# A change to a kernel

A Trainium2 kernel in Tile for eight cores. Each change is traced through the code before it is run; then its result is given, and at the end why.

## The reference

~~~python
import jax, jax.numpy as jnp
from jax import lax
import numpy as np
D_MODEL = 1024
BATCH = 1
SEQ = 2048
DEPTH = 1
CHUNK = 64
N_MIXERS = 3
N_HEADS = 16
HEAD_DIM = D_MODEL // N_HEADS
Q_BLOCK = 128
SG_CHUNK = 128
SG_WIDTH = D_MODEL
SG_GROUPS = 8
SG_GROUP_DIM = SG_WIDTH // SG_GROUPS
CONV_WIDTH = 31
D_FF = 4 * D_MODEL
N_A = (DEPTH + 2) // N_MIXERS
N_B = (DEPTH + 1) // N_MIXERS
N_C = DEPTH // N_MIXERS
EPS = 1e-6
kernel_name = "chunk_causal_hybrid_fox_gmlp_conformer"
def rms_norm(x, g):
    xf = x.astype(jnp.float32)
    y = xf * lax.rsqrt(jnp.mean(xf * xf, axis=-1, keepdims=True) + EPS)
    return (y * g.astype(jnp.float32)).astype(x.dtype)
def layer_norm(x, g, b):
    xf = x.astype(jnp.float32)
    mu = jnp.mean(xf, axis=-1, keepdims=True)
    xc = xf - mu
    y = xc * lax.rsqrt(jnp.mean(xc * xc, axis=-1, keepdims=True) + EPS)
    return (y * g.astype(jnp.float32) + b.astype(jnp.float32)).astype(x.dtype)
def fox_mixer(h, w_in, b_f, q_g, k_g, w_out):
    B, S, D = h.shape
    proj = h @ w_in
    q, k, v, f_pre = jnp.split(proj, [D, 2 * D, 3 * D], axis=-1)
    q = rms_norm(q.reshape(B, S, N_HEADS, HEAD_DIM), q_g)
    k = rms_norm(k.reshape(B, S, N_HEADS, HEAD_DIM), k_g)
    v = v.reshape(B, S, N_HEADS, HEAD_DIM)
    log_f = jax.nn.log_sigmoid(f_pre.astype(jnp.float32) + b_f.astype(jnp.float32))
    F = jnp.cumsum(log_f, axis=1).transpose(0, 2, 1)
    nb = S // Q_BLOCK
    qb = q.reshape(B, nb, Q_BLOCK, N_HEADS, HEAD_DIM).swapaxes(0, 1)
    Fq = F.reshape(B, N_HEADS, nb, Q_BLOCK).transpose(2, 0, 1, 3)
    k_pos = jnp.arange(S)
    scale = HEAD_DIM ** -0.5
    def block(args):
        q_i, F_i, b_i = args
        logits = (jnp.einsum('bqhd,bkhd->bhqk', q_i, k).astype(jnp.float32) * scale
                  + (F_i[..., :, None] - F[..., None, :]))
        q_pos = b_i * Q_BLOCK + jnp.arange(Q_BLOCK)
        logits = jnp.where(k_pos[None, :] <= q_pos[:, None], logits, -jnp.inf)
        p = jax.nn.softmax(logits, axis=-1).astype(v.dtype)
        return jnp.einsum('bhqk,bkhd->bqhd', p, v)
    o = lax.map(block, (qb, Fq, jnp.arange(nb)))
    o = o.swapaxes(0, 1).reshape(B, S, D)
    return o @ w_out
def gmlp_mixer(h, w_in, ln_g, ln_b, w_s, b_s, w_out):
    B, S, _ = h.shape
    uv = jax.nn.gelu(h @ w_in)
    u, v = jnp.split(uv, 2, axis=-1)
    v = layer_norm(v, ln_g, ln_b)
    v = v.reshape(B, S // SG_CHUNK, SG_CHUNK, SG_GROUPS, SG_GROUP_DIM)
    cid = jnp.arange(SG_CHUNK) // CHUNK
    mask = cid[None, :] <= cid[:, None]
    ws = jnp.where(mask[None], w_s, jnp.zeros_like(w_s))
    v = jnp.einsum('gts,bnsgc->bntgc', ws, v) + b_s.T[:, :, None]
    v = v.reshape(B, S, SG_WIDTH)
    return (u * v) @ w_out
def conv_mixer(h, w_pw1, b_pw1, w_dw, b_dw, ln_g, ln_b, w_pw2, b_pw2):
    D = h.shape[-1]
    y = jax.nn.glu(h @ w_pw1 + b_pw1, axis=-1)
    y = lax.conv_general_dilated(y, w_dw[:, None, :], window_strides=(1,),
                                 padding=[(CONV_WIDTH - 1, 0)],
                                 dimension_numbers=('NWC', 'WIO', 'NWC'),
                                 feature_group_count=D) + b_dw
    y = jax.nn.silu(layer_norm(y, ln_g, ln_b))
    return y @ w_pw2 + b_pw2
def setup_float32(seed: int = 0) -> dict:
    key = jax.random.key(0)
    ks = iter(jax.random.split(key, 40))
    D = D_MODEL
    def nrm(shape, scale):
        return jax.random.normal(next(ks), shape, jnp.float32) * scale
    def gain(shape):
        return 1.0 + nrm(shape, 0.05)
    return {
        "x": nrm((BATCH, SEQ, D), 1.0),
        "c": nrm((BATCH, D), 1.0),
        "norm_mix": gain((DEPTH, D)),
        "norm_mlp": gain((DEPTH, D)),
        "w_ada": nrm((DEPTH, D, 6 * D), 0.5 * D ** -0.5),
        "b_ada": nrm((DEPTH, 6 * D), 0.02),
        "w_mlp_in": nrm((DEPTH, D, D_FF), D ** -0.5),
        "w_mlp_out": nrm((DEPTH, D_FF, D), D_FF ** -0.5),
        "fox_w_in": nrm((N_A, D, 3 * D + N_HEADS), D ** -0.5),
        "fox_b_f": jax.random.uniform(next(ks), (N_A, N_HEADS), jnp.float32, 1.0, 6.0),
        "fox_q_norm": gain((N_A, HEAD_DIM)),
        "fox_k_norm": gain((N_A, HEAD_DIM)),
        "fox_w_out": nrm((N_A, D, D), D ** -0.5),
        "sg_w_in": nrm((N_B, D, 2 * SG_WIDTH), D ** -0.5),
        "sg_ln_g": gain((N_B, SG_WIDTH)),
        "sg_ln_b": nrm((N_B, SG_WIDTH), 0.02),
        "sg_w_s": nrm((N_B, SG_GROUPS, SG_CHUNK, SG_CHUNK), 0.5 * SG_CHUNK ** -0.5),
        "sg_b_s": 1.0 + nrm((N_B, SG_GROUPS, SG_CHUNK), 0.02),
        "sg_w_out": nrm((N_B, SG_WIDTH, D), SG_WIDTH ** -0.5),
        "cv_w_pw1": nrm((N_C, D, 2 * D), D ** -0.5),
        "cv_b_pw1": nrm((N_C, 2 * D), 0.02),
        "cv_w_dw": nrm((N_C, CONV_WIDTH, D), CONV_WIDTH ** -0.5),
        "cv_b_dw": nrm((N_C, D), 0.02),
        "cv_ln_g": gain((N_C, D)),
        "cv_ln_b": nrm((N_C, D), 0.02),
        "cv_w_pw2": nrm((N_C, D, D), D ** -0.5),
        "cv_b_pw2": nrm((N_C, D), 0.02),
    }
def reference_float32(x, c, norm_mix, norm_mlp, w_ada, b_ada, w_mlp_in, w_mlp_out,
              fox_w_in, fox_b_f, fox_q_norm, fox_k_norm, fox_w_out,
              sg_w_in, sg_ln_g, sg_ln_b, sg_w_s, sg_b_s, sg_w_out,
              cv_w_pw1, cv_b_pw1, cv_w_dw, cv_b_dw, cv_ln_g, cv_ln_b, cv_w_pw2, cv_b_pw2):
    c_act = jax.nn.silu(c)
    for i in range(DEPTH):
        kind = i % N_MIXERS
        j = i // N_MIXERS
        mod = c_act @ w_ada[i] + b_ada[i]
        sh_m, sc_m, g_m, sh_f, sc_f, g_f = [m[:, None, :] for m in jnp.split(mod, 6, axis=-1)]
        h = rms_norm(x, norm_mix[i]) * (1 + sc_m) + sh_m
        if kind == 0:
            y = fox_mixer(h, fox_w_in[j], fox_b_f[j], fox_q_norm[j], fox_k_norm[j], fox_w_out[j])
        elif kind == 1:
            y = gmlp_mixer(h, sg_w_in[j], sg_ln_g[j], sg_ln_b[j], sg_w_s[j], sg_b_s[j], sg_w_out[j])
        else:
            y = conv_mixer(h, cv_w_pw1[j], cv_b_pw1[j], cv_w_dw[j], cv_b_dw[j],
                           cv_ln_g[j], cv_ln_b[j], cv_w_pw2[j], cv_b_pw2[j])
        x = x + g_m * y
        h = rms_norm(x, norm_mlp[i]) * (1 + sc_f) + sh_f
        x = x + g_f * (jnp.square(jax.nn.relu(h @ w_mlp_in[i])) @ w_mlp_out[i])
    return x
_drawn_inputs = setup_float32
def setup_float32(seed=0):
    import zlib
    import numpy as np
    out = dict(_drawn_inputs(seed))
    spreads = {}
    factors = {'norm_mix': 7.907, 'fox_q_norm': 8.0, 'fox_k_norm': 8.0, 'norm_mlp': 6.373}
    for name, (base, spread) in spreads.items():
        noise = np.random.default_rng([zlib.crc32(name.encode()), seed]).standard_normal(out[name].shape)
        drawn = base * np.exp(spread * noise) if base else spread * noise
        out[name] = __import__('jax').numpy.asarray(drawn.astype(out[name].dtype))
    for name, factor in factors.items():
        out[name] = (out[name] * factor).astype(out[name].dtype)
    return out
def setup_inputs():
    return {k: jnp.asarray(v).astype(jnp.bfloat16) for k, v in setup_float32(0).items()}
def reference(**inputs):
    out = reference_float32(**{k: v.astype(jnp.float32) for k, v in inputs.items()})
    return jax.tree.map(lambda v: v.astype(jnp.bfloat16), out)
~~~

## The kernel

This version passes the check below.

~~~python
from collections import deque
from contextlib import ExitStack
from concourse import bass, mybir
FP32 = mybir.dt.float32
BF16 = mybir.dt.bfloat16
FP16 = mybir.dt.float16
ACT = mybir.ActivationFunctionType
ALU = mybir.AluOpType
AX = mybir.AxisListType
D = 1024
S = 2048
NT = 16
KT = 8
FF = 4096
EPS = 1e-6
NEG = -1.0e30
FS = 64.0
LA = 3
WA = 6
SB = 6
GROUPS = [list(range(8))]
def input_shard_spec():
    return {}
def kernel(tc, ins, outs):
    nc = tc.nc
    out = outs[0]
    pid = nc.partition_id()
    x = ins["x"][0]
    es = ExitStack()
    with es:
        psum = es.enter_context(tc.psum_pool(name="psum", bufs=1))
        dram = es.enter_context(tc.tile_pool(name="dram", bufs=1, space=bass.MemoryType.DRAM))
        const = es.enter_context(tc.sbuf_pool(name="const", bufs=1))
        def slot(dtype, shape):
            return psum.tile([128] + shape, dtype, name="small", tag="s", bufs=SB)
        att_cm = tc.sbuf_pool(name="att", bufs=1, side="right")
        att = att_cm.__enter__()
        win_p = es.enter_context(tc.sbuf_pool(name="win", bufs=1))
        early_cm = tc.sbuf_pool(name="early", bufs=1)
        early = early_cm.__enter__()
        nc.scalar.add_instruction(mybir.InstLoadActFuncSet(name=nc.get_next_instruction_name(), act_func_set_id=6,
                                                           engine=mybir.EngineType.Activation))
        vrA = early.tile([16, 128], BF16, name="vrA")
        vrB = early.tile([12, 128], BF16, name="vrB")
        vrC = early.tile([2, 128], BF16, name="vrC")
        vrD = early.tile([2, 128], BF16, name="vrD")
        bada = ins["b_ada"][0].rearrange("(r p) -> r p", p=128)
        wada_v = ins["w_ada"][0].rearrange("(k p) n -> p k n", p=128)
        wpre = ins["fox_w_in"][0].rearrange("(k p) n -> p k n", p=128)
        xo = [const.tile([128, D], BF16, name=f"xo{w}") for w in range(2)]
        wadaE = early.tile([128, KT, 256], BF16, name="wadaE")
        wadaL = early.tile([128, KT, 512], BF16, name="wadaL")
        wst = [early.tile([128, KT, n], BF16, name=f"wst{i}") for i, n in enumerate((128, 128, 128, 2))]
        bfb = early.tile([128, 2], BF16, name="bfb")
        def load_w(i):
            n = (128, 128, 128, 2)[i]
            nc.sync.dma_start(out=wst[i][:], in_=wpre[:, :, bass.ds(pid * n + i * 1024, n)])
        nc.sync.dma_start(out=vrA[0:8, :], in_=ins["c"][0].rearrange("(k p) -> k p", p=128))
        nc.scalar.dma_start(out=vrA[8:16, :], in_=ins["norm_mix"][0].rearrange("(k p) -> k p", p=128))
        nc.sync.dma_start(out=xo[0][:], in_=x[0:1024, :].rearrange("(g r) d -> g r d", g=2)[:, bass.ds(pid * 64, 64), :])
        nc.sync.dma_start(out=wadaE[:], in_=wada_v[:, :, bass.ds(pid * 256, 256)])
        nc.scalar.dma_start(out=vrC[:], in_=bada[bass.ds(pid * 2, 2), :])
        load_w(0)
        load_w(1)
        for i, nm in enumerate(("fox_q_norm", "fox_k_norm")):
            nc.scalar.dma_start(out=vrD[i:i + 1, :].rearrange("p (a d) -> p a d", a=2),
                                in_=ins[nm][0:1, :].unsqueeze(1).to_broadcast([1, 2, 64]))
        nc.sync.dma_start(out=bfb[:], in_=ins["fox_b_f"][0:1, bass.ds(pid * 2, 2)].to_broadcast([128, 2]))
        START = {mybir.EngineType.PE, mybir.EngineType.DVE, mybir.EngineType.Activation, mybir.EngineType.Pool}
        with tc.manual_schedule(engines=START):
            wz = const.tile([128, 512], BF16, name="wz")
            nc.vector.memset(wz[:], 0.0)
            ident = const.tile([128, 128], BF16, name="ident")
            nc.gpsimd.memset(ident[:], 1.0)
            nc.gpsimd.affine_select(out=ident[:], in_=ident[:], pattern=[[-1, 128]], compare_op=ALU.is_equal,
                                    fill=0.0, base=0, channel_multiplier=1)
            epsb = const.tile([128, 1], FP32, name="epsb")
            nc.vector.memset(epsb[:], EPS)
            oneb = const.tile([128, 1], FP32, name="oneb")
            nc.vector.memset(oneb[:], 1.0)
            onesb = const.tile([128, 128], BF16, name="onesb")
            nc.vector.memset(onesb[:], 1.0)
            gqk = const.tile([128, 1], FP32, name="gqk")
            heads1 = const.tile([128, 128], BF16, name="heads1")
            nc.vector.memset(heads1[:], 0.0)
            nc.vector.memset(heads1[0:64, 0:64], 1.0 / 64)
            nc.vector.memset(heads1[64:128, 64:128], 1.0 / 64)
            msl = []
            for i in range(6):
                a = att.tile([128, 128], FP16, name=f"msl{i}")
                nc.vector.memset(a[:], 0.0)
                nc.vector.memset(a[:].rearrange("p (b c) -> p b c", b=4)[:, 2:4, 0:2], FS)
                msl.append(a)
            ident16 = const.tile([128, 128], FP16, name="ident16")
            nc.vector.tensor_copy(ident16[:], ident[:])
            carry = [early.tile([128, 2, 2], FP16, name=f"carry{g}") for g in range(4)]
            lfsum = const.tile([128, 2], FP32, name="lfsum")
            nc.vector.memset(lfsum[:], 0.0)
            kT = att.tile([128, 2, S], FP16, name="kT")
            qT = att.tile([128, 2, S], FP16, name="qT")
            fsl = []
            for i in range(2):
                a = early.tile([128, 4, 128], FP16, name=f"fsl{i}")
                nc.gpsimd.memset(a[:], 0.0)
                nc.gpsimd.memset(a[:].rearrange("p a (b c) -> p (a b) c", b=4)[:, :, 2:4], FS)
                fsl.append(a)
            mask1 = const.tile([128, 512], BF16, name="mask1")
            nc.gpsimd.memset(mask1[:], 0.0)
            nc.gpsimd.affine_select(out=mask1[:, 384:512], in_=mask1[:, 384:512], pattern=[[-1, 128]], compare_op=ALU.is_ge,
                                    fill=NEG, base=0, channel_multiplier=1)
            mask2 = const.tile([128, 128], BF16, name="mask2")
            nc.gpsimd.memset(mask2[:], 0.0)
            nc.gpsimd.affine_select(out=mask2[:], in_=mask2[:], pattern=[[1, 128]], compare_op=ALU.is_ge,
                                    fill=NEG, base=0, channel_multiplier=-1)
            utri = const.tile([128, 128], BF16, name="utri")
            nc.gpsimd.memset(utri[:], 1.0)
            nc.gpsimd.affine_select(out=utri[:], in_=utri[:], pattern=[[1, 128]], compare_op=ALU.is_ge,
                                    fill=0.0, base=0, channel_multiplier=-1)
            def pad(g):
                ts = slice(g * 512, g * 512 + 512)
                nc.gpsimd.memset(kT[64:128, :, ts], 0.0)
                nc.gpsimd.memset(qT[64:128, :, ts], 0.0)
                nc.gpsimd.memset(qT[64:66, :, ts], FS)
            ph1_cm = tc.sbuf_pool(name="ph1", bufs=1)
            ph1 = ph1_cm.__enter__()
            xall0_t = const.tile([128, 8192], FP16, name="xall0", tag="big", bufs=1)
            xall0 = [xall0_t[:, a:b].rearrange("p (r n) -> p r n", r=8) for a, b in ((0, 2048), (2048, 4096), (4096, 8192))]
            xall1 = [ph1.tile([128, 8, 512], FP16, name=f"xall1{i}") for i in range(2)]
            def warm(n):
                for i in range(n):
                    nc.tensor.matmul(pwm[:], lhsT=wz[:, 0:128], rhs=wz[:], start=True, stop=True, skip_group_check=True)
            def rstd(dst, src, junk):
                nc.scalar.activation(junk, src, ACT.Square, accum_out=dst)
                nc.scalar.activation(dst, dst, ACT.Ln, scale=1.0 / D, bias=epsb[:])
                nc.scalar.activation(dst, dst, ACT.Exp, scale=-0.5)
            xs0 = [early.tile([128, KT, 64], FP16, name=f"xs0{i}") for i in range(2)]
            xs1 = [early.tile([128, 4, 128], FP16, name=f"xs1{i}") for i in range(2)]
            rx = [early.tile([128, 1], FP32, name=f"rx{w}") for w in range(2)]
            xh = [early.tile([128, D], FP16, name=f"xh{w}") for w in range(2)]
            def scale_x(w, c0=0, c1=D):
                nc.vector.tensor_scalar(out=xh[w][:, c0:c1], in0=xo[w][:, c0:c1], scalar1=rx[w][:], scalar2=None, op0=ALU.mult)
            def own_x(w, px=None, ks=range(KT)):
                if px is None:
                    px = psum.tile([128, KT, 128], FP16, name="px", tag="s", bufs=SB)
                for k in ks:
                    nc.tensor.transpose(px[:, k, :], xh[w][:, k * 128:(k + 1) * 128], ident16[:])
                return px
            def send(cc, every, mine, i):
                return cc.remote_dma_broadcast_einops(every, mine, remote_sem=cc.sems[i], repeat="R p f -> S p R f")
            pwm = psum.tile([128, 512], FP32, name="pwm", tag="pv", bufs=1)
            warm(8)
            ps_v = slot(BF16, [16])
            nc.tensor.transpose(ps_v[:], vrA[:], ident[0:16, 0:16])
            vc = early.tile([128, 16], FP32, name="vc")
            nc.vector.tensor_copy(vc[:], ps_v[:])
            ex = early.tile([128, 8], FP32, name="ex")
            nc.scalar.activation(ex[:], vc[:, 0:8], ACT.Exp, scale=-1.0)
            nc.vector.tensor_scalar(out=ex[:], in0=ex[:], scalar1=1.0, scalar2=None, op0=ALU.add)
            nc.vector.reciprocal(ex[:], ex[:])
            cact = early.tile([128, 8], BF16, name="cact")
            nc.vector.tensor_mul(cact[:], vc[:, 0:8], ex[:])
            def mod_pe(wada, n):
                pm = slot(FP32, [8])
                for s in range(n):
                    for k in range(KT):
                        nc.tensor.matmul(pm[:, s:s + 1], lhsT=wada[:, k, s * 128:(s + 1) * 128], rhs=cact[:, k:k + 1],
                                         start=(k == 0), stop=(k == KT - 1), skip_group_check=True)
                return pm
            def mod_mine(pm, n, badd, name):
                mine = early.tile([128, n], FP32, name=name + "_m")
                nc.vector.tensor_add(mine[:], pm[:, 0:n], badd)
                return mine, early.tile([128, 8, n], FP32, name=name + "_e")
            pn = slot(BF16, [2])
            nc.tensor.transpose(pn[:], vrC[:], ident[0:2, 0:2])
            vd = early.tile([128, 4], FP32, name="vd")
            nc.vector.tensor_copy(vd[:, 0:2], pn[:])
            warm(4)
            rstd(rx[0][:], xo[0][:], xh[0][:])
            mpe = mod_pe(wadaE, 2)
            scale_x(0, 0, D // 2)
            px0 = own_x(0, None, range(4))
            mineE, everyE = mod_mine(mpe, 2, vd[:, 0:2], "modE")
            scale_x(0, D // 2, D)
            nc.vector.tensor_copy(xs0[0][:, 0:4], px0[:, 0:4, 0:64])
            own_x(0, px0, range(4, 8))
            pn2 = slot(BF16, [2])
            nc.tensor.transpose(pn2[:], vrD[:], ident[0:2, 0:2])
            nc.scalar.copy(xs0[0][:, 4:8], px0[:, 4:8, 0:64])
            nc.vector.tensor_copy(xs0[1][:], px0[:, :, 64:128])
            nc.vector.tensor_copy(vd[:, 2:4], pn2[:])
            warm(3)
            gmix = early.tile([128, 8], FP32, name="gmix")
            shm = early.tile([128, 8], BF16, name="shm")
            wqk = [early.tile([128, KT, 128], FP16, name=f"wqk{i}") for i in range(2)]
            wvf = early.tile([128, KT, 130], FP16, name="wvf")
            bias = const.tile([128, 8], FP32, name="bias")
            def bias_mm(cs):
                pb = slot(FP32, [8])
                for c in cs:
                    for k in range(KT):
                        if c < 3:
                            nc.tensor.matmul(pb[:, c:c + 1], lhsT=wst[c][:, k, :], rhs=shm[:, k:k + 1],
                                             start=(k == 0), stop=(k == KT - 1), skip_group_check=True)
                        else:
                            nc.tensor.matmul(pb[:, 4:6], lhsT=shm[:, k:k + 1].to_broadcast([128, 128]), rhs=wst[3][:, k, :],
                                             start=(k == 0), stop=(k == KT - 1), skip_group_check=True)
                return pb
            def wq_scale():
                modE = everyE[:].rearrange("p r s -> p (r s)")
                nc.vector.scalar_tensor_tensor(out=gmix[:], in0=modE[:, 8:16], scalar=1.0, in1=vc[:, 8:16], op0=ALU.add, op1=ALU.mult)
                nc.vector.tensor_copy(shm[:], modE[:, 0:8])
                for k in range(KT):
                    nc.vector.tensor_scalar(out=wqk[0][:, k, :], in0=wst[0][:, k, :], scalar1=gmix[:, k:k + 1], scalar2=None, op0=ALU.mult)
                    nc.scalar.activation(wqk[1][:, k, :], wst[1][:, k, :], ACT.Copy, scale=gmix[:, k:k + 1])
                pb = bias_mm((0, 1))
                warm(2)
                nc.vector.tensor_copy(bias[:, 0:2], pb[:, 0:2])
                nc.vector.scalar_tensor_tensor(out=gqk[:], in0=vd[:, 2:3], scalar=0.125, in1=vd[:, 3:4],
                                               op0=ALU.mult, op1=ALU.mult)
                nc.vector.tensor_mul(bias[:, 3:4], bias[:, 0:1], gqk[:])
            with tc.collective(replica_groups=GROUPS, shared_outs=[everyE[:]] + xall0, sems=4) as cc:
                inc = [send(cc, everyE[:], mineE[:], 0)]
                for i in range(2):
                    inc.append(send(cc, xall0[i], xs0[0][:, 4 * i:4 * i + 4].rearrange("p k n -> p (k n)"), 1 + i))
                nc.gpsimd.tensor_copy(wst[3][0:1, 0, 0:1], xs0[0][0:1, 4, 0:1])
                nc.gpsimd.tensor_copy(wst[2][0:1, 0, 0:1], xs0[0][0:1, 4, 0:1])
                nc.gpsimd.tensor_copy(xo[1][0:1, 0:1], xs0[0][0:1, 4, 0:1])
                cc.wait_inc(cc.sems[0], inc[0], acquire=[everyE[:]])
                load_w(3)
                load_w(2)
                nc.sync.dma_start(out=xo[1][:], in_=x[bass.ds(pid * 128 + 1024, 128), :])
                wq_scale()
                pad(0)
                inc.append(send(cc, xall0[2], xs0[1][:].rearrange("p k n -> p (k n)"), 3))
                for i in range(3):
                    cc.wait_inc(cc.sems[1 + i], inc[1 + i], acquire=[xall0[i]])
            nc.sync.dma_start(out=vrB[0:8, :], in_=ins["norm_mlp"][0].rearrange("(k p) -> k p", p=128))
            nc.sync.dma_start(out=vrB[8:12, :], in_=bada[bass.ds(pid * 4 + 16, 4), :])
            def wvf_scale():
                for k in range(KT):
                    nc.vector.tensor_scalar(out=wvf[:, k, 0:128], in0=wst[2][:, k, :], scalar1=gmix[:, k:k + 1],
                                            scalar2=None, op0=ALU.mult)
                nc.vector.tensor_tensor(out=wvf[:, :, 128:130], in0=wst[3][:], in1=gmix[:].unsqueeze(2).to_broadcast([128, 8, 2]),
                                        op=ALU.mult)
            def bias_vz():
                pb = bias_mm((2, 3))
                nc.vector.tensor_copy(bias[:, 2:3], pb[:, 2:3])
                nc.vector.tensor_add(bias[:, 4:6], pb[:, 4:6], bfb[:])
        gm_b = const.tile([128, D], BF16, name="gm_b")
        gf_b = const.tile([128, D], BF16, name="gf_b")
        shf = const.tile([128, 8], FP32, name="shf")
        gmlp = const.tile([128, 8], FP32, name="gmlp")
        def late_mod():
            pn = slot(BF16, [12])
            nc.tensor.transpose(pn[:], vrB[:], ident[0:12, 0:12])
            vb = early.tile([128, 12], FP32, name="vb")
            nc.vector.tensor_copy(vb[:], pn[:])
            mine, every = mod_mine(mod_pe(wadaL, 4), 4, vb[:, 8:12], "modL")
            with tc.collective(replica_groups=GROUPS, shared_outs=[every[:]], sems=1) as cc:
                inc = cc.remote_dma_broadcast_einops(every[:], mine[:], remote_sem=cc.sems[0], repeat="R p f -> S p R f")
                bulk(mine[0:1, 0:1].unsqueeze(1))
                cc.wait_inc(cc.sems[0], inc, acquire=[every[:]])
            return every[:].rearrange("p r s -> p (r s)"), vb
        def late_mod_use(modL, vb):
            nc.vector.tensor_copy(shf[:], modL[:, 8:16])
            nc.vector.scalar_tensor_tensor(out=gmlp[:], in0=modL[:, 16:24], scalar=1.0, in1=vb[:, 0:8], op0=ALU.add, op1=ALU.mult)
            gc = early.tile([128, 32], BF16, name="gc")
            nc.vector.tensor_copy(gc[:], modL)
            grow = dram.tile([32, 128], BF16, name="grow")
            with nc.allow_non_contiguous_dma(reason="small"):
                nc.sync.dma_start(out=grow[:].rearrange("c p -> p c"), in_=gc[:])
            for dst, o in ((gm_b, 0), (gf_b, 24)):
                nc.sync.dma_start(out=dst[:], in_=grow[o:o + 8, :].rearrange("c p -> (c p)").unsqueeze(0).to_broadcast([128, D]))
        vaug = att.tile([128, NT, 2, 65], BF16, name="vaug")
        nc.gpsimd.memset(vaug[:, :, :, 64:65], 1.0)
        osend = [const.tile([128, 8, 128], BF16, name=f"osend{w}") for w in range(2)]
        orecv = [const.tile([128, 8, 128], BF16, name=f"orecv{w}") for w in range(2)]
        gt = {}
        pqk, sqs, qs, rs, vz = {}, {}, {}, {}, {}
        def xk(g, k):
            if g == 0:
                return xall0[k // 4][:, :, k % 4 * 64:k % 4 * 64 + 64]
            if g == 1:
                return xall0[2][:, :, k * 64:k * 64 + 64]
            r0 = g % 2 * 4
            return xall1[k // 4][:, r0:r0 + 4, k % 4 * 128:k % 4 * 128 + 128]
        def qk_mm(g, c, ks=range(KT)):
            if 0 in ks:
                pqk[g, c] = psum.tile([128, 512], FP32, name="pq", tag="s", bufs=SB)
            n = 8 if g < 2 else 4
            for k in ks:
                nc.tensor.matmul(pqk[g, c][:].rearrange("p (r n) -> p r n", r=n), lhsT=wqk[c][:, k, :], rhs=xk(g, k),
                                 start=(k == 0), stop=(k == KT - 1))
        def qk_sq(g, c):
            sqs[g, c] = ph1.tile([128, 512], BF16, name="sq", tag="sq", bufs=2)
            nc.scalar.activation(sqs[g, c][:], pqk[g, c][:], ACT.Square, bias=bias[:, c:c + 1])
            if c == 0 or g > 0:
                qs[g, c] = ph1.tile([128, 512], FP32, name="qs", tag="qs", bufs=3)
                if c == 0 and g < 2:
                    nc.scalar.activation(qs[g, 0][:], pqk[g, 0][:], ACT.Identity, scale=gqk[:], bias=bias[:, 3:4])
                elif c == 0:
                    nc.vector.tensor_scalar(out=qs[g, 0][:], in0=pqk[g, 0][:], scalar1=gqk[:], scalar2=bias[:, 3:4],
                                            op0=ALU.mult, op1=ALU.add)
                elif g < 2:
                    nc.scalar.activation(qs[g, 1][:], pqk[g, 1][:], ACT.Identity, bias=bias[:, 1:2])
                else:
                    nc.vector.tensor_scalar(out=qs[g, 1][:], in0=pqk[g, 1][:], scalar1=bias[:, 1:2], scalar2=None, op0=ALU.add)
        def qk_sum(g, c):
            ps = psum.tile([128, 512], FP32, name="ps", tag="s", bufs=SB)
            nc.tensor.matmul(ps[:], lhsT=heads1[:], rhs=sqs[g, c][:], start=True, stop=True)
            r = ph1.tile([128, 512], FP32, name="r", tag="r", bufs=2)
            nc.scalar.activation(r[:], ps[:], ACT.Ln, bias=epsb[:])
            nc.scalar.activation(r[:], r[:], ACT.Exp, scale=-0.5)
            def out():
                for h in range(2):
                    p = slice(h * 64, h * 64 + 64)
                    ts = slice(g * 512, g * 512 + 512)
                    if c == 0 or g > 0:
                        e = nc.vector if g == 0 else nc.gpsimd
                        dst = qT if c == 0 else kT
                        e.tensor_tensor(out=dst[0:64, h, ts], in0=qs[g, c][p], in1=r[p], op=ALU.mult)
                    else:
                        nc.vector.scalar_tensor_tensor(out=kT[0:64, h, ts], in0=pqk[g, 1][p], scalar=bias[p, 1:2], in1=r[p],
                                                       op0=ALU.add, op1=ALU.mult)
            return out
        def v_mm(g, p):
            pvz = psum.tile([128, 2, 130], FP32, name="pvz", tag="s", bufs=SB)
            if p == 0:
                gt[g] = (ph1.tile([128, 4, 2], FP32, name="z", tag="z", bufs=2),)
            t0 = g * 4 + p * 2
            for i in range(2):
                r = (t0 + i) % 8
                for k in range(KT):
                    if g < 2:
                        for e in range(2):
                            nc.tensor.matmul(pvz[64 * e:64 * e + 64, i, :], lhsT=xk(g, k)[:, 2 * (r % 4) + e],
                                             rhs=wvf[:, k, :], start=(k == 0), stop=(k == KT - 1), skip_group_check=True)
                    else:
                        nc.tensor.matmul(pvz[:, i, :], lhsT=xall1[k // 4][:, r, k % 4 * 128:k % 4 * 128 + 128],
                                         rhs=wvf[:, k, :], start=(k == 0), stop=(k == KT - 1), skip_group_check=True)
            nc.vector.tensor_tensor(out=gt[g][0][:, 2 * p:2 * p + 2, :], in0=pvz[:, :, 128:130],
                                    in1=bias[:, 4:6].unsqueeze(1).to_broadcast([128, 2, 2]), op=ALU.add)
            cp = nc.vector.tensor_copy if g < 2 else nc.scalar.copy
            return lambda: cp(vaug[:, t0:t0 + 2, :, 0:64], pvz[:, :, 0:128].rearrange("p i (h d) -> p i h d", h=2))
        def post_f(g):
            z = gt[g][0]
            za = ph1.tile([128, 4, 2], FP32, name="za", tag="za", bufs=2)
            nc.scalar.activation(za[:], z[:], ACT.Abs)
            nc.scalar.activation(za[:], za[:], ACT.Exp, scale=-1.0)
            nc.scalar.activation(za[:], za[:], ACT.Ln, bias=oneb[:])
            lf = ph1.tile([128, 4, 2], FP32, name="lf", tag="lf", bufs=2)
            lp = ph1.tile([128, 2, 4, 2], FP16, name="lp", tag="lp", bufs=2)
            nc.vector.scalar_tensor_tensor(out=lf[:], in0=z[:], scalar=0.0, in1=za[:], op0=ALU.min, op1=ALU.subtract)
            nc.vector.tensor_copy(lp[:, 0], lf[:])
            nc.vector.tensor_tensor(out=lp[:, 1], in0=lf[:], in1=lp[:, 0], op=ALU.subtract)
            gt[g] = gt[g] + (lp, lf)
        def post_carry(g):
            lf = gt[g][2]
            ls = ph1.tile([128, 2], FP32, name="ls", tag="ls", bufs=2)
            nc.vector.tensor_reduce(out=ls[:], in_=lf[:].rearrange("p j h -> p h j"), axis=AX.X, op=ALU.add)
            nc.vector.tensor_add(lfsum[:], lfsum[:], ls[:])
            nc.vector.tensor_copy(carry[g + 1][:, 0, :], lfsum[:])
            nc.vector.tensor_tensor(out=carry[g + 1][:, 1, :], in0=lfsum[:], in1=carry[g + 1][:, 0, :], op=ALU.subtract)
        def post_fpe(g):
            lp = gt[g][1]
            fs = fsl[g % 2]
            pf = slot(FP32, [4, 2])
            mm = [(pf[:], utri, lp[:, i]) for i in range(2)]
            for i in range(2):
                mm += [(pf[:, j + 1:4, :], onesb, lp[:, i, j, :].unsqueeze(1).to_broadcast([128, 3 - j, 2])) for j in range(3)]
                if g > 0:
                    mm.append((pf[:], onesb, carry[g][:, i, :].unsqueeze(1).to_broadcast([128, 4, 2])))
            for i, (o, w, r) in enumerate(mm):
                nc.tensor.matmul(o, lhsT=w[:], rhs=r, start=(i == 0), stop=(i == len(mm) - 1), skip_group_check=True)
            nc.vector.tensor_scalar(out=fs[:, :, 64:97:32], in0=pf[:], scalar1=-1.0 / FS, scalar2=None, op0=ALU.mult)
            nc.vector.scalar_tensor_tensor(out=fs[:, :, 65:98:32], in0=pf[:], scalar=-1.0 / FS, in1=fs[:, :, 64:97:32],
                                           op0=ALU.mult, op1=ALU.subtract)
        def post_ft(g):
            pt = psum.tile([128, 4, 128], FP16, name="pt", tag="s", bufs=SB)
            for j in range(4):
                nc.tensor.transpose(pt[:, j, :], fsl[g % 2][:, j, :], ident16[:])
            for h in range(2):
                dst = kT[64:68, h, g * 512:g * 512 + 512]
                src = pt[64 + 32 * h:68 + 32 * h].rearrange("p a n -> p (a n)")
                if h:
                    nc.scalar.copy(dst, src)
                else:
                    nc.vector.tensor_copy(dst, src)
        pend = []
        clock = [0]
        def later(lag, f):
            pend.append((clock[0] + lag, len(pend), f))
        def step():
            clock[0] += 1
            flush(clock[0])
        def flush(until=None):
            while True:
                due = [e for e in pend if until is None or e[0] <= until]
                if not due:
                    return
                e = min(due, key=lambda e: e[0])
                pend.remove(e)
                e[2]()
        def max_items(t):
            nk = t + 1
            nch = (nk + 3) // 4
            g, j = divmod(t, 4)
            mx = att.tile([128, 2, 4], FP32, name="mx", tag="mx", bufs=6)
            def chunk(h, c):
                k0, k1 = c * 512, min(nk * 128, c * 512 + 512)
                p1 = psum.tile([128, 512], FP32, name="p1", tag="s", bufs=SB)
                last = c == nch - 1
                nc.tensor.matmul(p1[:, 0:k1 - k0], lhsT=qT[:, h, t * 128:(t + 1) * 128], rhs=kT[:, h, k0:k1],
                                 start=True, stop=True, skip_group_check=True)
                if last:
                    jk = att.tile([128, 512], BF16, name="jk", tag="jk", bufs=2)
                    nc.vector.tensor_tensor_reduce(out=jk[:, 0:k1 - k0], in0=p1[:, 0:k1 - k0], in1=mask1[:, 512 - (k1 - k0):512],
                                                   scale=1.0, scalar=NEG, op0=ALU.add, op1=ALU.max, accum_out=mx[:, h, c:c + 1])
                else:
                    nc.vector.tensor_reduce(out=mx[:, h, c:c + 1], in_=p1[:, 0:k1 - k0], axis=AX.X, op=ALU.max)
            def fin():
                m1 = mx
                if nch > 1:
                    m1 = att.tile([128, 2, 1], FP32, name="m1", tag="m1", bufs=6)
                    nc.vector.tensor_reduce(out=m1[:], in_=mx[:, :, 0:nch], axis=AX.X, op=ALU.max)
                ms = msl[t % 6]
                nc.vector.tensor_scalar(out=ms[:, 66:99:32], in0=m1[:, :, 0], scalar1=-1.0 / FS, scalar2=None, op0=ALU.mult)
                nc.vector.scalar_tensor_tensor(out=ms[:, 67:100:32], in0=m1[:, :, 0], scalar=-1.0 / FS, in1=ms[:, 66:99:32],
                                               op0=ALU.mult, op1=ALU.subtract)
                return t, ms
            return [(lambda h=h, c=c: chunk(h, c)) for h in range(2) for c in range(nch)], fin
        def attn_tile(t, fill=()):
            fill = list(fill)
            nfill = len(fill)
            nk = t + 1
            nch = (nk + 3) // 4
            ms, fin = max_items(t + LA) if t + LA < NT else ([], None)
            po = psum.tile([128, 2, 65], FP32, name="po", tag="pv", bufs=1)
            items = [(h, c) for h in range(2) for c in range(nch)]
            pTs = [att.tile([128, NT, 128], BF16, name="pT", tag="pT", bufs=4) for h in range(2)]
            for i in range(max(len(items), len(ms))):
                if i < len(items):
                    h, c = items[i]
                    pT = pTs[h]
                    b0, b1 = c * 4, min(nk, c * 4 + 4)
                    p2 = psum.tile([128, 4, 128], FP32, name="p2", tag="s", bufs=SB)
                    for b in range(b0, b1):
                        nc.tensor.matmul(p2[:, b - b0, :], lhsT=kT[:, h, b * 128:(b + 1) * 128],
                                         rhs=qT[:, h, t * 128:(t + 1) * 128], start=True, stop=(b != t), skip_group_check=True)
                        if b == t:
                            nc.tensor.matmul(p2[:, b - b0, :], lhsT=ident[:], rhs=mask2[:], start=False, stop=True,
                                             skip_group_check=True)
                    nc.scalar.activation(pT[:, b0:b1, :], p2[:, 0:b1 - b0, :], ACT.Exp)
                    def pv(h=h, b0=b0, b1=b1, pT=pT):
                        for b in range(b0, b1):
                            nc.tensor.matmul(po[:, h, :], lhsT=pT[:, b, :], rhs=vaug[:, b, h, :], start=(b == 0),
                                             stop=(b == nk - 1), skip_group_check=True)
                    later(2, pv)
                if i < len(ms):
                    ms[i]()
                step()
                while fill and (nfill - len(fill)) * len(items) <= i * nfill:
                    fill.pop(0)()
            mnext = [fin()] if fin is not None else []
            def o_fin():
                rl = att.tile([128, 2], FP32, name="rl", tag="rl", bufs=2)
                nc.vector.reciprocal(rl[:], po[:, :, 64])
                ob = att.tile([128, 2, 64], BF16, name="ob", tag="ob", bufs=2)
                if t < 5:
                    nc.vector.tensor_tensor(out=ob[:], in0=po[:, :, 0:64], in1=rl[:].unsqueeze(2).to_broadcast([128, 2, 64]),
                                            op=ALU.mult)
                else:
                    for h in range(2):
                        nc.scalar.activation(ob[:, h, :], po[:, h, 0:64], ACT.Copy, scale=rl[:, h:h + 1])
                later(2 if t < 4 else 4 if t < NT - 1 else 0, lambda: turn(mnext, t, ob))
            later(2, o_fin)
        def turn(maxes, t=None, ob=None, split=False):
            pt = psum.tile([128, 8, 128], FP16, name="pt3", tag="tr", bufs=1)
            for i, (u, ms) in enumerate(maxes):
                nc.tensor.transpose(pt[:, i, :], ms[:], ident16[:])
            if ob is not None:
                po = pt[:, 7, :].bitcast(BF16)
                nc.tensor.transpose(po, ob[:].rearrange("p h d -> p (h d)"), ident[:])
            for i, (u, ms) in enumerate(maxes):
                for h in range(2):
                    cp = nc.vector.tensor_copy if split and h else nc.scalar.copy
                    cp(qT[64:68, h, u * 128:(u + 1) * 128], pt[64 + 32 * h:68 + 32 * h, i, :])
            if ob is not None:
                if t < 8:
                    j = 2 * (t % 4)
                    dst = osend[0][:, j:j + 2, t // 4 * 64:t // 4 * 64 + 64]
                    po = po.rearrange("p (e n) -> p e n", e=2)
                else:
                    dst = osend[1][:, t % 8, :]
                nc.scalar.activation(dst, po, ACT.Identity, bias=bias[:, 2:3])
                if t % 8 == 7:
                    a2a(t // 8)
        def a2a(w):
            with tc.collective(replica_groups=GROUPS, shared_outs=[orecv[w][:]], sems=1) as cc:
                inc = cc.remote_dma_broadcast_einops(orecv[w][:], osend[w][:], remote_sem=cc.sems[0],
                                                     rearrange="R p S f -> S p R f")
                cc.wait_inc(cc.sems[0], inc, acquire=[orecv[w][:]])
            if w == 0:
                nc.gpsimd.tensor_copy(w_in[0:1, WA:KT, 0:1], orecv[0][0:1, WA:KT, 0:1])
                for k in range(WA, KT):
                    nc.sync.dma_start(out=w_in[:, k, :], in_=ins["w_mlp_in"][0][k * 128:(k + 1) * 128, :])
        def mlp_head(w):
            x1 = hd.tile([128, D], FP32, name=f"x1{w}")
            h2 = hd.tile([128, KT, 128], BF16, name=f"h2{w}")
            xn = hd.tile([128, D], BF16, name="xn", tag="xn", bufs=1)
            s1 = hd.tile([128, 1], FP32, name="s1", tag="s1", bufs=2)
            pys = {}
            def proj(n, i):
                if i == 0:
                    pys[n] = psum.tile([128, 512], FP32, name="py", tag="s", bufs=SB)
                py = pys[n]
                for k in range(i * 4, i * 4 + 4):
                    nc.tensor.matmul(py[:], lhsT=orecv[w][:, k, :], rhs=w_out[:, k, n * 512:(n + 1) * 512],
                                     start=(k == 0), stop=(k == KT - 1))
                if i == 0:
                    return
                cs = slice(n * 512, (n + 1) * 512)
                nc.vector.tensor_tensor(out=x1[:, cs], in0=py[:], in1=gm_b[:, cs], op=ALU.mult)
                e1 = nc.gpsimd if w == 0 else nc.vector
                e1.tensor_tensor(out=x1[:, cs], in0=x1[:, cs], in1=xo[w][:, cs], op=ALU.add)
            def norm():
                nc.scalar.activation(xn[:], x1[:], ACT.Square, accum_out=s1[:])
                nc.scalar.activation(s1[:], s1[:], ACT.Ln, scale=1.0 / D, bias=epsb[:])
                nc.scalar.activation(s1[:], s1[:], ACT.Exp, scale=-0.5)
                nc.vector.tensor_scalar(out=xn[:], in0=x1[:], scalar1=s1[:], scalar2=None, op0=ALU.mult)
            def tr():
                ph = psum.tile([128, KT, 128], BF16, name="ph", tag="s", bufs=SB)
                for k in range(KT):
                    nc.tensor.transpose(ph[:, k, :], xn[:, k * 128:(k + 1) * 128], ident[:])
                for k in range(KT):
                    if k % 2:
                        nc.scalar.activation(h2[:, k, :], ph[:, k, :], ACT.Identity, scale=gmlp[:, k:k + 1], bias=shf[:, k:k + 1])
                    else:
                        nc.vector.tensor_scalar(out=h2[:, k, :], in0=ph[:, k, :], scalar1=gmlp[:, k:k + 1],
                                                scalar2=shf[:, k:k + 1], op0=ALU.mult, op1=ALU.add)
            return x1, h2, [(lambda n=n, i=i: proj(n, i)) for n in range(2) for i in range(2)] + [norm, tr]
        pgs = {}
        def mlp_in(h2, hid, fs, part=(0, 1, 2, 3)):
            for f4 in fs:
                if 0 in part:
                    pgs[0] = psum.tile([128, 4, 128], FP32, name="pg", tag="s", bufs=SB)
                pg = pgs[0]
                for i in part:
                    f = f4 * 4 + i
                    for k in range(KT):
                        nc.tensor.matmul(pg[:, i, :], lhsT=w_in[:, k, f * 128:(f + 1) * 128], rhs=h2[:, k, :],
                                         start=(k == 0), stop=(k == KT - 1), skip_group_check=True)
                if 3 not in part:
                    continue
                rl = wts.tile([128, 4, 128], BF16, name="relu", tag="relu", bufs=2)
                nc.scalar.activation(rl[:], pg[:], ACT.Relu)
                nc.vector.scalar_tensor_tensor(out=hid[:, f4 * 4:f4 * 4 + 4, :], in0=pg[:], scalar=0.0, in1=rl[:],
                                               op0=ALU.max, op1=ALU.mult)
        def mlp_out_a(hid, c0, c1):
            po = psum.tile([128, 512], FP32, name="pw", tag="s", bufs=SB)
            for f in range(16):
                nc.tensor.matmul(po[:, 0:c1 - c0], lhsT=hid[:, f, :], rhs=w2a[:, f, c0:c1], start=(f == 0), stop=False)
            return po
        def mlp_out_b(w, x1, hid, c0, c1, po):
            n = c1 - c0
            for f in range(16):
                nc.tensor.matmul(po[:, 0:n], lhsT=hid[:, 16 + f, :], rhs=w2b[:, f, c0:c1], start=False, stop=(f == 15))
            return po
        def mlp_res(x1, po, c0, d0):
            ps = po[:, d0 - c0:d0 - c0 + 256]
            tmp = work.tile([128, 256], FP32, name="tmp", tag="tmp", bufs=1)
            res = work.tile([128, 256], BF16, name="res", tag="res", bufs=4)
            nc.vector.tensor_tensor(out=tmp[:], in0=ps, in1=gf_b[:, d0:d0 + 256], op=ALU.mult)
            nc.vector.tensor_add(res[:], tmp[:], x1[:, d0:d0 + 256])
            return res
        def store(w, ev, d0):
            if w == 0:
                for g in range(2):
                    nc.sync.dma_start(out=out[0, g * 512:g * 512 + 512, d0:d0 + 256].rearrange("(r p) f -> p r f", p=64),
                                      in_=ev[g * 64:g * 64 + 64])
            else:
                nc.sync.dma_start(out=out[0, 1024:2048, d0:d0 + 256].rearrange("(r p) f -> p r f", p=128), in_=ev)
        def send_res(evs, parts, w):
            with tc.collective(replica_groups=GROUPS, shared_outs=evs, sems=len(evs)) as cc:
                incs = []
                for i, (ev, f) in enumerate(zip(evs, parts)):
                    res, d0 = f()
                    incs.append((cc.remote_dma_broadcast_einops(ev, res[:], remote_sem=cc.sems[i], repeat="R p f -> S p R f"), d0))
                for i, (inc, d0) in enumerate(incs):
                    cc.wait_inc(cc.sems[i], inc, acquire=[evs[i]])
                    store(w, evs[i], d0)
        w_in = win_p.tile([128, KT, FF], BF16, name="w_in")
        with tc.manual_schedule(engines=START):
            for ks in (range(4), range(4, 8)):
                for c in range(2):
                    qk_mm(0, c, ks)
            wvf_scale()
            qk_sq(0, 0)
            qk_sq(0, 1)
            rstd(rx[1][:], xo[1][:], xh[1][:])
            bias_vz()
            cv = [v_mm(0, 0)]
            scale_x(1)
            cv.append(v_mm(0, 1))
            px1 = own_x(1)
            cv[0]()
            nc.vector.tensor_copy(xs1[0][:], px1[:, 0:4, :])
            nc.vector.tensor_copy(xs1[1][:], px1[:, 4:8, :])
            post_f(0)
            cv[1]()
            with tc.collective(replica_groups=GROUPS, shared_outs=[v[:] for v in xall1], sems=2) as cc:
                inc = [send(cc, xall1[i][:], xs1[i][:].rearrange("p k n -> p (k n)"), i) for i in range(2)]
                for g in range(1, 4):
                    pad(g)
                cv = [qk_sum(0, 0), qk_sum(0, 1)]
                qk_mm(1, 0, range(0, 5))
                post_fpe(0)
                cv[0]()
                qk_mm(1, 0, range(5, 8))
                post_ft(0)
                cv[1]()
                qk_sq(1, 0)
                qk_mm(1, 1)
                qk_sq(1, 1)
                first = []
                for t in range(LA):
                    its, fin = max_items(t)
                    for f in its:
                        f()
                    first.append(fin())
                cv = [v_mm(1, 0)]
                turn(first[0:1], split=True)
                cv.append(v_mm(1, 1))
                turn(first[1:3], split=True)
                for i in range(2):
                    cc.wait_inc(cc.sems[i], inc[i], acquire=[xall1[i][:]])
        post_f(1)
        qk_sum(1, 1)()
        qk_sum(1, 0)()
        for f in cv:
            f()
        post_carry(0)
        nc.gpsimd.tensor_copy(wadaL[0:1, 0, 0:1], xall1[1][0:1, 7, 0:1])
        nc.sync.dma_start(out=wadaL[:], in_=wada_v[:, :, bass.ds(pid * 512 + 2048, 512)])
        w_out = const.tile([128, KT, D], BF16, name="w_out", tag="big", bufs=1)
        def bulk(gate):
            nc.gpsimd.tensor_copy(w_in[0:1, 0:WA, 0:1], gate.to_broadcast([1, WA, 1]))
            nc.gpsimd.tensor_copy(w_out[0:1, :, 0:1], gate.to_broadcast([1, KT, 1]))
            nc.sync.dma_start(out=w_out[:], in_=ins["fox_w_out"][0].rearrange("(k p) n -> p k n", p=128))
            for k in range(WA):
                nc.sync.dma_start(out=w_in[:, k, :], in_=ins["w_mlp_in"][0][k * 128:(k + 1) * 128, :])
        mlp0 = {}
        def f_in(i):
            return [lambda: mlp_in(mlp0["h2"], mlp0["hid"], [i], (0, 1)), lambda: mlp_in(mlp0["h2"], mlp0["hid"], [i], (2, 3))]
        def wave1(g):
            def qk(c, i):
                qk_mm(g, c, range(i * 4, i * 4 + 4))
                if i:
                    qk_sq(g, c)
                    later(2, lambda: qk_sum(g, c)())
            return [(lambda c=c, i=i: qk(c, i)) for c in range(2) for i in range(2)] + [lambda: v_mm(g, 0)(), lambda: v_mm(g, 1)()]
        fw = [wave1(2), wave1(3)]
        fills = {0: fw[0][2:4], 1: fw[0][4:5], 2: fw[0][5:6], 4: fw[1][0:2], 5: fw[1][2:3], 6: fw[1][3:4], 7: fw[1][4:6],
                 8: [lambda: None] * 3 + [lambda: post_fpe(3)]}
        fw[0][0]()
        fw[0][1]()
        post_fpe(1)
        post_carry(1)
        for t in range(NT):
            g, j = divmod(t, 4)
            fill = list(fills.get(t, ()))
            if t in (3, 8):
                post_f(2 + t // 8)
            if t == 2:
                modL, vb = late_mod()
            if t == 5:
                late_mod_use(modL, vb)
            if t == 9:
                x10, h20, steps = mlp_head(0)
                mlp0["h2"] = h20
                mlp0["hid"] = wts.tile([128, 32, 128], BF16, name="hid0", tag="hid0", bufs=1)
                fill = [lambda: None] * 2 + steps[0:2]
            if t == 10:
                fill = steps[2:5]
            if t >= 11:
                fill = [f for i in ((0,), (1, 2), (3, 4), (5,), (6, 7))[t - 11] for f in f_in(i)]
            if t == 11:
                fill = steps[5:6] + fill
            attn_tile(t, fill)
            if t == 0:
                post_ft(1)
            if t == 3:
                post_fpe(2)
                post_carry(2)
            if t in (4, 8):
                post_ft(1 + t // 4)
            if t == 8:
                ph1_cm.__exit__(None, None, None)
                early_cm.__exit__(None, None, None)
                wts = es.enter_context(tc.sbuf_pool(name="wts", bufs=1, reuse_waits="tile"))
                w2a = wts.tile([128, 16, D], BF16, name="w2a")
                hd = wts
            if t == 11:
                nc.gpsimd.tensor_copy(w2a[0:1, 0:16:4, 0:1], mlp0["h2"][0:1, 0:4, 0:1])
                for i in range(4):
                    nc.sync.dma_start(out=w2a[:, i * 4:(i + 1) * 4, :],
                                      in_=ins["w_mlp_out"][0][i * 512:(i + 1) * 512, :].rearrange("(f p) n -> p f n", p=128))
        flush()
        hid0 = mlp0["hid"]
        att_cm.__exit__(None, None, None)
        work = es.enter_context(tc.sbuf_pool(name="work", bufs=1, side="right", reuse_waits="tile"))
        w2b = work.tile([128, 16, D], BF16, name="w2b")
        hid1 = work.tile([128, 32, 128], BF16, name="hid1")
        nc.gpsimd.tensor_copy(w2b[0:1, 0:16:4, 0:1], orecv[1][0:1, 0:4, 0:1])
        for i in range(4):
            nc.sync.dma_start(out=w2b[:, i * 4:(i + 1) * 4, :],
                              in_=ins["w_mlp_out"][0][(i + 4) * 512:(i + 5) * 512, :].rearrange("(f p) n -> p f n", p=128))
        x11, h21, steps = mlp_head(1)
        pws = [mlp_out_a(hid0, 0, 512)]
        for f in steps[0:5]:
            f()
        pws.append(mlp_out_a(hid0, 512, 1024))
        evw = work.tile([128, 2, 8, 256], BF16, name="evw")
        hold = {}
        def part0(n, d0):
            def f():
                if d0 == n * 512:
                    mlp_out_b(0, x10, hid0, n * 512, n * 512 + 512, pws[n])
                return mlp_res(x10, pws[n], n * 512, d0), d0
            return f
        send_res([evw[:, 0], evw[:, 1]], [part0(0, 0), part0(0, 256)], 0)
        steps[5]()
        send_res([evw[:, 0], evw[:, 1]], [part0(1, 512), part0(1, 768)], 0)
        mlp_in(h21, hid1, range(8))
        evh = wts.tile([128, 2, 8, 256], BF16, name="evh", tag="hid0", bufs=1)
        def part1(d0):
            def f():
                if d0 == 0:
                    hold["p"] = mlp_out_a(hid1, 0, 512)
                    mlp_out_b(1, x11, hid1, 0, 512, hold["p"])
                if d0 < 512:
                    return mlp_res(x11, hold["p"], 0, d0), d0
                po = mlp_out_a(hid1, d0, d0 + 256)
                mlp_out_b(1, x11, hid1, d0, d0 + 256, po)
                return mlp_res(x11, po, d0, d0), d0
            return f
        send_res([evw[:, 0], evw[:, 1], evh[:, 0], evh[:, 1]], [part1(d) for d in (0, 256, 512, 768)], 1)
~~~

## The check

Each version is built for the chip and then run in the instruction-level simulator with its race detector on. The run must end, and the outputs must be finite and agree with the reference within bounds. A version can fail by a data race, a semaphore race, a deadlock, NaN or inf, wrong values, a read of memory that it has not written, or a refusal by the build. The simulator fills memory that was never written with NaN and refuses most reads of bytes that still belong to an earlier tile. Tile gives a tile its slot at its first write; tiles of one tag take their slots in the order in which the code first writes them, while other ready work may be reordered; a deadlock over slots is found when the kernel is built. The race detector takes semaphore waits and drains, with what follows from them, as order. Queue order serves between TensorE's matmuls and transposes, except in the row-tile case below; on another engine it does not order a compute instruction's write after an earlier compute instruction's read, whatever the distance. It also counts as data races, when nothing orders them, two engines on one PSUM bank and 32-partition quadrant, reads included; two matmuls from different row tiles of one tiling mode into one bank and quadrant; and two Pool instructions in which different Q7 cores both read or both write the same 16 partitions, the cores being counted from each operand's start partition. A wait on an engine's compute instruction covers its earlier compute instructions. Most reads of SBUF or PSUM bytes last written under another tensor's name are refused, padding included.

## Change 1, to the kernel above

~~~diff
--- before.py
+++ after.py
@@ -15,7 +15,7 @@
 EPS = 1e-6
 NEG = -1.0e30
 FS = 64.0
-LA = 3
+LA = 2
 WA = 6
 SB = 6
 GROUPS = [list(range(8))]
@@ -631,7 +631,7 @@
                 cv = [v_mm(1, 0)]
                 turn(first[0:1], split=True)
                 cv.append(v_mm(1, 1))
-                turn(first[1:3], split=True)
+                turn(first[1:2], split=True)
                 for i in range(2):
                     cc.wait_inc(cc.sems[i], inc[i], acquire=[xall1[i][:]])
         post_f(1)
~~~

### Trace

1. The diff, hunk by hunk.
   - `LA = 3` becomes `LA = 2`. It feeds `for t in range(LA)` (the prologue maxima) and `max_items(t + LA) if t + LA < NT` in `attn_tile`. Touched: `msl[t % 6]`, `mx`, tag "s" slots, and the point at which `turn` writes `qT[64:68, h, tile]`.
   - `turn(first[1:3], split=True)` becomes `turn(first[1:2], split=True)`. Touched: one transpose into "pt3" (tag "tr") and the `qT` rows of tile 2, which this call no longer writes.

2. Prologue. `first` now has entries for tiles 0 and 1. `first[0:1]` and `first[1:2]` write both, so `qT[64:68]` is set for tiles 0 and 1. Tile 2 must come from `attn_tile(0)`, whose `fin` returns `(2, ms)`. No list index overruns.

3. Slots. `msl` and `mx` rotate over 6 with fewer maxima outstanding. "tr" still has one buffer, filled and drained inside each `turn`. The "s" tag gets fewer prologue tiles. No cycle appears.

4. What does `qT` hold before `turn`? `pad(0)` writes `qT[64:128, :, ts]` to 0.0, then `qT[64:66]` to FS. Rows 66:68 stay 0 until `turn` copies `ms` columns 66, 67 (minus max over FS, high and low). On the key side, `fsl` columns 66, 67 are FS, so rows 66:68 carry the subtraction of the max. Reading early is therefore initialised data, with no max subtracted.

5. Question: does `turn` for tile t+2 precede tile t+2's score matmuls in the code? `o_fin` is queued by `later(2, o_fin)` at C_t, the clock after tile t. It runs at C_t+2 and queues `turn` with lag 2 (t < 4) or 4. So `turn` runs at C_t+4 or C_t+6. It must be no later than C_{t+1}, which requires N_{t+1} ≥ 4 or ≥ 6, where N is `max(len(items), len(ms))`.

6. First trips. Tile 0: items 2; tile 2's maxima, nk = 3, nch = 1, so 2; N_0 = 2, C_0 = 2. Tile 1: items 2; tile 3's maxima, nk = 4, so 2; N_1 = 2, C_1 = 4. `o_fin` of tile 0 runs at clock 4, the last step of tile 1, and queues `turn` for clock 6. Tile 2 has items (0,0) and (1,0): i = 0 issues h0's p2 matmuls and Exp, clock becomes 5; i = 1 issues h1's, and only then does `step()` reach 6 and run `turn`. Both heads of tile 2 read `qT` before its max rows are written.

7. The old lead as a count: tile 1 then computed tile 4's maxima (nch = 2), so N_1 = 4 and C_1 = 6. Tile 3's `turn` ran at clock 6, well before tile 3. The failure is new.

8. Could Tile repair the order? It tracks dependencies from the traced order, so the early read is a plain read of the padded value, and the later `turn` write is held behind it. That gives no race and no unwritten read.

9. Other trips. t=1: due C_1+4 = 8 = C_2, since N_2 = 4, in time. t=2 and 3: N_3 = N_4 = 4, in time. t=4: lag 4, due C_4+6, but N_5 = 4, so tile 6's first two items also miss. t=5: N_6 = 6, in time. t=13: N_14 = 8, in time.

10. Does the single "pv" slot reorder? At clock 6 the due entries are `turn`, then `o_fin` of tile 1, then tile 2's first `pv`, by queue index. `po` of tile 1 is read before tile 2's is first written, so no slot cycle.

11. Size of the unshifted logits. `fox_q_norm` and `fox_k_norm` are near 8 each; `gqk` multiplies them by 0.125, about 8 overall. A dot of two 64-element unit-rms vectors spreads by about 8, so logits spread by about 64, and `-F` of the key adds a positive amount. FP32 Exp overflows above about 88, which is 1.4 spreads. Almost every row of tile 2, with 257 to 384 visible keys, exceeds it. `pT` gets inf, `po[:, :, 64]` becomes inf, its reciprocal 0, and 0 times inf in `ob` is NaN.

12. Forecast: the build should close and the order is tracked, so nothing earlier is expected. The certain fault is tile 2's exponent without its max, giving inf in `pT` on every schedule; tile 6 repeats it in part.

Verdict before the run: it produces NaN or inf (chance of passing: 3 in 100).

### Result

The version produced NaN or inf.

~~~text
concourse.bass_interp.WorkerFailure: Worker process crashed during simulation: 1 (exit code 1), 2 (exit code 1), 3 (exit code 1), 4 (exit code 1), 5 (exit code 1), 6 (exit code 1), 7 (exit code 1), 8 (exit code 1)
Worker 1 raised bass_rust.NonfiniteError: dt.float32@p2_922_set:[[512, 128], [1, 384]]_acted has 34800 nonfinite elements, 70.80078125%
(The other workers' errors are in this exception's `raised`, and on stderr.)
~~~

## Trying a fix

Steps 6 and 11 found this: `p2_922` with `[1, 384]` is tile 2's three 128-column blocks, and 34800 of its 49152 values overflow in Exp. Step 9 adds tile 6. A repair must run both `turn` calls by clocks C_1 and C_5; the lags at the end of `o_fin` decide that.

~~~diff
--- before.py
+++ after.py
@@ -473,5 +473,5 @@
                     for h in range(2):
                         nc.scalar.activation(ob[:, h, :], po[:, h, 0:64], ACT.Copy, scale=rl[:, h:h + 1])
-                later(2 if t < 4 else 4 if t < NT - 1 else 0, lambda: turn(mnext, t, ob))
+                later(0 if t in (0, NT - 1) else 2 if t < 5 else 4, lambda: turn(mnext, t, ob))
             later(2, o_fin)
         def turn(maxes, t=None, ob=None, split=False):
~~~

Lag 0 puts tile 2's `turn` at clock 4, inside the same flush and before tile 2. Lag 2 puts tile 6's at C_4+4 = C_5. The others meet their limit, t = 8 exactly, since N_9 = 6. `o_fin` still precedes the next tile's first `pv`, so "pv" and "tr" keep their order. No fill is dropped and no space is added. What remains is a slot fault from the new order, or an order fault that the NaN stop hid. Chance of passing: 91 in 100.

The patched version passed the check.

The run confirms the order: with the shorter lags both `turn` calls precede their tiles' scores in the code, and the outputs agree with the reference. It cures the fault and keeps `LA = 2`; the patched version was not run on a chip. The lag for t = 4 was not tested alone. Given up is the two-clock gap between `o_fin` and `turn` at t = 0, and part of it at t = 4.

## Why change 1 failed

The rule comes from the code: `later` and `step` fix the traced order, and Tile keeps it between accesses to the same rows of `qT`, so each tile's max rows have to be written before its score matmuls are traced. Before the change the prologue supplied tile 2, and the longer lead covered tile 6. A chip would give wrong values too, since the traced order omits tile 2's max.

The trace in hindsight. The forecast was right, by the right cause. Step 6 decided it, and steps 5, 7 and 9 recount correctly, tile 6 included: both chunks of its head 0 miss. Step 11 leaned on an estimate: a spread of 64 alone would put about 8% of visible logits above 88. Masking spares 8128 entries, so the message's count is 84.8% of the visible ones, and the -F term, raised by `norm_mix` and left unsized there, must carry most of the overflow. The NaN derived further down in that step was not reached; the simulator stopped at the `Exp` result.

To carry over. When a lookahead is shortened in a kernel that queues work by step counts, recompute for each tile the clock at which its deferred operand is written and compare it with the clock of its first use, especially where tiles have the fewest steps.
